# A change to a kernel

A Trainium2 kernel in raw Bass. Each change is traced through the code before it is run; then its result is given, and at the end why.

## The inputs

From the reference program:

~~~python
D_MODEL = 1024
BATCH = 1
SEQ = 512
DEPTH = 1
DEC_BATCH = 1
DEC_SEQ = 64
PAST_LEN = 512
CHUNK = 64
SSM_WIDTH = D_MODEL
SSM_GROUP = 16
SSM_GROUPS = SSM_WIDTH // SSM_GROUP
SSM_STATE = 64
N_HEADS = 16
HEAD_DIM = 64
N_KV_HEADS = 4
Q_PER_KV = N_HEADS // N_KV_HEADS
ATT_WIDTH = N_HEADS * HEAD_DIM
KV_WIDTH = N_KV_HEADS * HEAD_DIM
WINDOW = 128
WIN_CHUNKS = WINDOW // CHUNK
N_MEM = 256
X_HEADS = 4
X_HEAD_DIM = D_MODEL // X_HEADS
X_WIDTH = X_HEADS * X_HEAD_DIM
D_FF = 4 * D_MODEL
EPS = 1e-6
NEG_INF = -1e30
OFF_Q = SSM_WIDTH
OFF_K = OFF_Q + ATT_WIDTH
OFF_V = OFF_K + KV_WIDTH
OFF_GS = OFF_V + KV_WIDTH
OFF_GA = OFF_GS + D_MODEL
IN_WIDTH = OFF_GA + D_MODEL
kernel_name = "hybrid_s5_swa_streaming_step"
~~~

The reference program's inputs, by name, type and shape:

~~~text
x_prompt: float32 [1, 512, 1024]
x_sample: float32 [1, 64, 1024]
mem_prompt: float32 [1, 256, 1024]
cache_win_k: float32 [1, 1, 128, 4, 64]
cache_win_v: float32 [1, 1, 128, 4, 64]
state_ssm_re: float32 [1, 1, 64, 64]
state_ssm_im: float32 [1, 1, 64, 64]
cache_mem_k: float32 [1, 1, 256, 4, 256]
cache_mem_v: float32 [1, 1, 256, 4, 256]
norm_mix_pre: float32 [1, 1024]
norm_mix_post: float32 [1, 1024]
w_in: float32 [1, 1024, 4608]
ssm_a_re: float32 [1, 64, 64]
ssm_a_im: float32 [1, 64, 64]
ssm_log_dt: float32 [1, 64]
ssm_b_re: float32 [1, 64, 64, 16]
ssm_b_im: float32 [1, 64, 64, 16]
ssm_c_re: float32 [1, 64, 16, 64]
ssm_c_im: float32 [1, 64, 16, 64]
ssm_d: float32 [1, 1024]
w_glu: float32 [1, 1024, 1024]
attn_sinks: float32 [1, 16]
p_ssm: float32 [1, 1024, 1024]
p_att: float32 [1, 1024, 1024]
w_out: float32 [1, 1024, 1024]
norm_x_pre: float32 [1, 1024]
norm_x_post: float32 [1, 1024]
norm_mem: float32 [1, 1024]
w_xq: float32 [1, 1024, 1024]
w_xk: float32 [1, 1024, 1024]
w_xv: float32 [1, 1024, 1024]
w_xo: float32 [1, 1024, 1024]
norm_ff_pre: float32 [1, 1024]
norm_ff_post: float32 [1, 1024]
w_ff1: float32 [1, 1024, 4096]
w_ff2: float32 [1, 4096, 1024]
~~~

## The kernel

This version passes the check below. Parts that the changes do not touch are left out, as marked.

~~~python
import math
from contextlib import ExitStack
import concourse.bass as bass
from concourse import mybir
F32 = mybir.dt.float32
F32R = mybir.dt.float32r
I32 = mybir.dt.int32
ACT = mybir.ActivationFunctionType
ALU = mybir.AluOpType
AX = mybir.AxisListType
P = 128
D = 1024
KT = D // P
TP, TS = 512, 64
TT = TP + TS
HT = TT // 2
EPS = 1e-6
NMEM = 256
CH = 64
NKV, HD = 4, 64
KV = NKV * HD
PAIRS = 32
SB = 4
NB = TT // SB
# ... lines 25 to 31 left out
T_Z, T_PATT, T_GLU, T_PSSM, T_WOUT = 0, 36, 44, 52, 60
T_XK, T_XV, T_XQ, T_XO, T_FF = 68, 76, 84, 92, 100
QUARTERS = 4
T_END = T_FF + 16 * QUARTERS
AHEAD = 3
SSM_SLABS = {m: list(range(12 + 4 * m, 16 + 4 * m)) for m in range(-1, 5)}
SSM_SLABS[5], SSM_SLABS[6] = [32, 33], [34, 35]
G_MIX_PRE, G_MIX_POST, G_X_PRE, G_X_POST, G_MEM, G_FF_PRE, G_FF_POST, G_D = range(8)
# ... lines 40 to 43 left out
        self.eng, self.sem, self.base, self.k, self.i, self.per = eng, sem, 0, 0, None, 0
# ... lines 45 to 55 left out
def build(nc, a):
    ds = bass.ds
    ctx = ExitStack()
    with ctx:
        def at(off, name, shape, dt=F32):
            with ExitStack() as s:
                if off:
                    s.enter_context(nc.sbuf_tensor(f"below_{name}", [P, off // 4], F32))
                return s.enter_context(nc.sbuf_tensor(name, shape, dt))
# ... lines 65 to 67 left out
        N0 = W0 + 10 * KT * P * 4
        Z0 = N0 + 5 * TT * 4
        S0 = Z0 + 20 * TT * 4
        ident = at(0, "ident", [P, P])
        ones = at(512, "ones", [P, P])
        gains = at(1024, "gains", [P, 64])
        eps = at(1280, "eps", [P, 1])
# ... lines 75 to 84 left out
        rden = at(3712, "rden", [P, 2, 8])
        esink = at(3776, "esink", [P, 2, 8])
# ... lines 87 to 92 stand in the diff
        wraw = [at(W0 + s * 4096, f"wraw{s}", [P, KT, P]) for s in range(2)]
        wH = [at(W0 + (2 + s) * 4096, f"wH{s}", [P, KT, P], F32R) for s in range(4)]
# ... lines 95 to 101 stand in the diff
        xin = at(Q0, "xin", [P, 5, D])
        xn = at(Z0, "xn", [P, 2, D])
        xsq = [at(X0 + i * 4096, f"xsq{i}", [P, D]) for i in range(4)] + [at(N0, "xsq4", [P, D])]
# ... lines 105 to 144 left out
        bias = nxt("bias", [P, 8, 192])
# ... lines 146 to 151 left out
        ks = nxt("ks", [P, 2, 192])
# ... lines 153 to 157 left out
        cidi = at(S0, "cidi", [P, NB], I32)
        m1 = at(Q0, "m1", [P, KT, TT])
        bH = at(S0, "bH", [P, KT, TT], F32R)
        bL = at(S0 + KT * TT * 4, "bL", [P, KT, TT], F32R)
        gate = at(S0 + 36864, "gate", [P, 2, TT])
        gsig = at(S0 + 36864 + 2 * TT * 4, "gsig", [P, 2, TT])
# ... lines 164 to 170 stand in the diff
        mkT = at(S0 + 16384, "mkT", [P, KT, NMEM])
        smk = at(S0 + 24576, "smk", [P, 2, D])
        mvT = at(S0 + 32768, "mvT", [P, 2, NMEM])
        smkT = at(Q0, "smkT", [P, KT, NMEM])
        smv = at(Q0 + 8192, "smv", [P, 2, D])
        xq = at(Z0, "xq", [P, KT, TT])
        pc = [at(S0 + 32768 + b * 4096, f"pc{b}", [P, 4, NMEM]) for b in range(2)]
        ptc = at(S0 + 40960, "ptc", [P, 4, 2, P])
        yst = at(S0, "yst", [P, 5, D])
        gp = ctx.enter_context(nc.psum_tensor("gp", [P, 4, 512], F32))
        sp_ = ctx.enter_context(nc.psum_tensor("sp", [P, 4, 512], F32))
        x_copy = nc.dram_tensor("x_scratch", (P, KT * TT), F32).ap()
        gates = nc.dram_tensor("gates_scratch", (16, P, TT), F32).ap()
        def sem(name):
            return ctx.enter_context(nc.semaphore(name))
# ... lines 186 to 205 left out
        wl_done = sem("wl_done")
        gemm_done = sem("gemm_done")
        evac_act = sem("evac_act")
        evac_dve = sem("evac_dve")
        in_h = sem("in_h")
        in_l = sem("in_l")
        raw_ready = sem("raw_ready")
# ... lines 213 to 221 left out
        xt_cp = sem("xt_cp")
        g_ps = sem("g_ps")
# ... lines 224 to 230 stand in the diff
        disc_a = sem("disc_a")
        coef_ready = sem("coef_ready")
# ... lines 233 to 286 left out
        x_done = sem("x_done")
        yt_ps = sem("yt_ps")
        yt_cp = sem("yt_cp")
# ... lines 290 to 292 left out
        w_of = {n: a[n][0].rearrange("(k p) c -> p k c", p=P)
                for n in ("w_in", "p_att", "w_glu", "p_ssm", "w_out", "w_xk", "w_xv", "w_xq", "w_xo", "w_ff1")}
# ... lines 295 to 303 stand in the diff
            def load_w(t, s, src):
                if not isinstance(t, int) or t >= 2:
                    sp.wait_ge(wl_done, t - 1)
                sp.dma_start(wraw[s][:], src).then_inc(w_loaded[s], 16)
            for i, (t0, n) in enumerate(tok):
                src = a["x_prompt"][0, t0:t0 + n, :] if i < 4 else a["x_sample"][0]
                sp.dma_start(xin[0:n, i, :], src).then_inc(x_loaded[i], 16)
# ... lines 311 to 315 left out
            for i, name in enumerate(("ssm_a_re", "ssm_a_im", None, "state_ssm_re", "state_ssm_im")):
                if name:
                    src = a[name][0] if len(a[name].shape) == 3 else a[name][0, 0]
                    sp.dma_start(st5[:, i, :], src.rearrange("(r g) p -> r (g p)", g=2)).then_inc(st5_loaded, 16)
# ... lines 320 to 335 left out
            for t0, name in ((T_PATT, "p_att"), (T_GLU, "w_glu"), (T_PSSM, "p_ssm"), (T_WOUT, "w_out"), (T_XK, "w_xk"),
                             (T_XV, "w_xv"), (T_XQ, "w_xq"), (T_XO, "w_xo")):
                for j in range(8):
                    load_w(t0 + j, j % 2, w_of[name][:, :, j * P:(j + 1) * P])
                    if t0 == T_PATT and j >= 3:
                        load_gate = j - 3
                        if load_gate == 0:
                            for s in range(2):
                                sp.wait_ge(gate_stored[s], 16 * 8)
                            sp.wait_ge(att_done, 9)
                            sp.wait_ge(y_ps, 8)
                            sp.dma_start(x[:].rearrange("p k c -> p (k c)"), x_copy).then_inc(x_back, 16)
                        if load_gate >= 2:
                            sp.wait_ge(gsig_ready, load_gate - 1)
                        sp.dma_start(gate[:, load_gate % 2], gates[8 + load_gate]).then_inc(gate_loaded[load_gate % 2], 16)
                    if t0 == T_GLU and j < 7:
                        n = 5 + j
                        sp.wait_ge(gsig_ready, n - 1)
                        sp.dma_start(gate[:, n % 2], gates[8 + n if n < 8 else n - 8]).then_inc(gate_loaded[n % 2], 16)
                    if (t0 == T_PSSM and j >= 6) or (t0 == T_WOUT and j < 2):
# ... lines 356 to 366 stand in the diff
                        sp.wait_ge(gemm_done, T_XK)
                        sp.dma_start(smk[:], a["cache_mem_k"][0, 0].rearrange("(m p) h d -> p m (h d)", p=P)).then_inc(smk_loaded, 16)
                        sp.dma_start(smv[:], a["cache_mem_v"][0, 0].rearrange("(m p) h d -> p m (h d)", p=P)).then_inc(smv_loaded, 16)
            with sp.Fori(0, QUARTERS) as q:
                for j in range(8):
                    load_w(T_FF + 16 * q + j, j % 2, w_of["w_ff1"][:, :, ds(1024 * q + j * P, P)])
                for j in range(8):
                    load_w(T_FF + 8 + 16 * q + j, j % 2, w_ff2[:, ds(8 * q, 8), j * P:(j + 1) * P])
            for h in range(2):
                sp.wait_ge(yt_cp, 4 * (h + 1))
                c = slice(512 * h, 512 * (h + 1))
                sp.dma_start(a["y_prompt"][0].rearrange("(t p) c -> p t c", p=P)[:, :, c], yst[:, 0:4, c]).then_inc(stored, 16)
                sp.dma_start(a["y_sample"][0][:, c], yst[0:TS, 4, c]).then_inc(stored, 16)
            sp.wait_ge(stored, 16 * 6)
            sp.wait_ge(state_stored, 16 * 8)
            sp.wait_ge(mem_stored, 16 * 2)
        @block.gpsimd
        def _(pool):
# ... lines 385 to 479 left out
            def queries(n, b):
                if not isinstance(n, int) or n >= 2:
                        pool.wait_ge(s_ps, n - 1)
                for half in range(2):
                    for par in range(2):
                        src = z[64 * par:64 * par + 64, 8:16, ds(CH * n, CH)] \
                            .rearrange("p (s h j) q -> p h s j q", s=2, j=2)[:, half]
                        dst = qc[b][64 * half:64 * half + 64].rearrange("p (s h a) j q -> p h a s j q", s=2, h=2)[:, half, par]
                        last = g.tensor_copy(dst, src)
                        if (half, par) != (1, 1):
                            seq(last)
                last.then_inc(qc_ready, 1)
# ... lines 492 to 497 stand in the diff
            s_ = nc.scalar
            def split_h(t, j):
                w, s = j % 2, j % 4
                act.wait_ge(w_loaded[w], 8 * (t - w) + 16)
                if not isinstance(t, int) or t >= 4:
                    act.wait_ge(gemm_done, t - 3)
                s_.activation(wH[s][:], wraw[w][:], ACT.Copy).then_inc(wh_done, 1)
            def result(j):
                return gp[:, 2 * (j % 2):2 * (j % 2) + 2, 0:HT]
            def halves(ap):
                return ap.rearrange("p (h c) -> p h c", h=2)
# ... lines 509 to 517 left out
            def row_h(i):
                t0, n = tok[i]
# ... lines 520 to 523 left out
                last.then_inc(xh_done, 1) if i < 4 else last.then_inc(in_h, KT)
# ... lines 525 to 527 left out
            s_.activation(gains[:], sp_[:, 3, 0:64], ACT.Copy).then_inc(g_cp, 1)
            act.wait_ge(g_cp, 1)
            for i in range(5):
                row_h(i)
                if i < 3:
                    row_root(i + 2)
# ... lines 534 to 549 stand in the diff
                act.wait_ge(raw_ready, n_raw[0])
                s_.activation(dst, src, ACT.Copy).then_inc(in_h, 1)
            def evac_z(t, j):
                act.wait_ge(gemm_done, t + 1)
                dst = halves(z[:, t, :]) if isinstance(t, int) else halves(z[:, ds(t, 1), :].rearrange("p o c -> p (o c)"))
                s_.activation(dst, result(j), ACT.Copy).then_inc(evac_act, 1)
            for t in range(8):
                split_h(t + AHEAD, t + AHEAD)
                if t == 0:
                    act.wait_ge(st_ps, 1)
                    s_.activation(dz[:, 0:5, :], sp_[:, 3, 0:160].rearrange("p (i r) -> p i r", i=5), ACT.Copy).then_inc(st_cp, 1)
                if t == 1:
                    act.wait_ge(st_ps, 2)
                    for c in range(2):
                        for q in range(2):
                            src = sp_[0:64, 2 * c + q, :].rearrange("p (r g k) -> p g r k", g=2, k=16)
# ... lines 566 to 579 left out
                for i in {3: (0, 1), 4: (2, 3), 5: (4,)}.get(t, ()):
                    t0, n = tok[i]
                    for kh in range(2):
                        act.wait_ge(xt_ps, 2 * i + kh + 1)
                        src = sp_[:, (2 * i + kh) % 4, :].rearrange("p (k c) -> p k c", k=4)[:, :, 0:n]
# ... lines 585 to 591 left out
            def u_build(m, b):
# ... lines 593 to 595 left out
                for j in range(PB):
                    src = z[32 * j:32 * j + 32, ds(m, 1), :].rearrange("p o (c s) -> p (o s) c", s=SB)
# ... lines 598 to 628 left out
            with nc.allow_non_contiguous_dma(reason="16 sinks, once"):
                for j in range(2):
                    src = a["attn_sinks"][0].rearrange("(r j p) -> j r p", j=2, p=2)[j]
# ... lines 632 to 717 left out
            def mem_norm(i):
                act.wait_ge(mem_loaded[i], 16)
                if i == 1:
                    act.wait_ge(mm_ps, 1)
                seq(s_.activation(memn[:], memr[:], ACT.Square, accum_out=memss[:, i:i + 1]))
                s_.activation(memss[:, 2 + i:3 + i], memss[:, i:i + 1], ACT.Sqrt, bias=eps[:, 0:1], scale=1.0 / D) \
                  .then_inc(mn_ready, 1)
            def mem_cut(i):
                act.wait_ge(mm_ps, i + 1)
                for k in range(KT):
                    last = s_.activation(mmH[:, k, i * P:(i + 1) * P], sp_[:, 2 + k // 4, (k % 4) * P:(k % 4 + 1) * P],
                                         ACT.Copy, scale=gains[:, 8 * G_MEM + k:8 * G_MEM + k + 1])
                last.then_inc(mmh_done, 1)
            for j in range(8):
                t = T_WOUT + j
                split_h(t + AHEAD, j + AHEAD)
# ... lines 734 to 744 stand in the diff
                if t >= T_XV + 2:
                    act.wait_ge(kvt_ps, t - T_XK - 1)
                dst = mkT[:, j, :] if t < T_XV else mvT[:, j % 2, :]
                s_.activation(dst, gp[:, 2 * (j % 2), 0:NMEM], ACT.Copy).then_inc(evac_act, 1)
# ... lines 749 to 763 stand in the diff
                              sp_[:, 2 + i % 2, :].rearrange("p (k c) -> p k c", k=2), ACT.Copy).then_inc(smk_cp, 1)
            act.wait_ge(kvt_cp, 16)
# ... lines 766 to 775 stand in the diff
                if i >= 2:
                    act.wait_ge(xpt_ps, 2 * i - 2)
                for h in range(4):
                    last = s_.activation(pc[i % 2][0:n, h, :], gp[0:n, 2 * (i % 2) + h // 2, (h % 2) * NMEM:(h % 2 + 1) * NMEM],
                                         ACT.Exp, bias=negm[0:n, i % 2, h:h + 1], scale=1.0 / 16,
                                         accum_out=den[0:n, i % 2, h:h + 1])
                last.then_inc(xp_ready, 1)
            def cross_out(i):
                t0, n = tok[i]
# ... lines 785 to 787 left out
                s_.activation(ptc[:, 0:2, :, 0:n].rearrange("p h m q -> p (h m) q"),
                              sp_[:, 0, :].rearrange("p (i q) -> p i q", i=4)[:, :, 0:n], ACT.Copy).then_inc(xpt_cp, 1)
                act.wait_ge(xpt_ps, 2 * i + 2)
                s_.activation(ptc[:, 2:4, :, 0:n].rearrange("p h m q -> p (h m) q"),
                              sp_[:, 1, :].rearrange("p (i q) -> p i q", i=4)[:, :, 0:n], ACT.Copy).then_inc(xpt_cp, 1)
# ... lines 793 to 795 left out
                s_.activation(aH[:, :, t0:t0 + n].rearrange("p (b k) q -> p b k q", b=2),
                              sp_[:, 2:4, :].rearrange("p b (k q) -> p b k q", k=4)[:, :, :, 0:n], ACT.Copy).then_inc(ca_h, 1)
# ... lines 798 to 800 left out
                cross_out(i)
# ... lines 802 to 830 stand in the diff
            ff(QUARTERS - 1, True)
            root(5)
# ... lines 833 to 840 stand in the diff
            v = nc.vector
            def split_l(t, j):
                w, s = j % 2, j % 4
                dve.wait_ge(wh_done, t + 1)
                v.tensor_tensor(wL[s][:], wraw[w][:], wH[s][:], ALU.subtract).then_inc(wl_done, 1)
            def result(j):
                return gp[:, 2 * (j % 2):2 * (j % 2) + 2, 0:HT]
            def halves(ap):
                return ap.rearrange("p (h c) -> p h c", h=2)
            n_in = [0]
            def cut_l(dst, src, h):
                n_in[0] += 1
                dve.wait_ge(in_h, n_in[0])
                v.tensor_tensor(dst, src, h, ALU.subtract).then_inc(in_l, 1)
# ... lines 855 to 864 left out
            def row_l(i):
                t0, n = tok[i]
# ... lines 867 to 873 left out
                last.then_inc(xl_done, 1) if i < 4 else last.then_inc(in_l, KT)
# ... lines 875 to 881 left out
            n_in[0] = KT
            split_l(2, 2)
            dve.wait_ge(st5_loaded, 80)
            v.tensor_copy(st5[:, 2, :].rearrange("r (g p) -> r g p", g=2),
# ... lines 886 to 918 stand in the diff
                seq(v.tensor_tensor(out, x0, x1, op))
            for t in range(8):
                split_l(t + AHEAD, t + AHEAD)
# ... lines 922 to 1139 left out
            for j in range(8):
# ... lines 1141 to 1144 left out
                dve.wait_ge(evac_dve, 8 + j + 1)
                dve.wait_ge(in_l, n_in[0])
                v.tensor_tensor(raw[:, j % 2], sq[:, j % 2], m1[:, j, :], ALU.add).then_inc(raw_ready, 1)
                cut_l(bL[:, j, :], raw[:, j % 2], bH[:, j, :])
            def mem_scale(i):
                dve.wait_ge(mn_ready, i + 1)
                seq(v.reciprocal(memss[:, 4 + i:5 + i], memss[:, 2 + i:3 + i]))
                v.tensor_scalar(memn[:], memr[:], memss[:, 4 + i:5 + i], None, ALU.mult).then_inc(memr_used, 1)
            def mem_cut(i):
                dve.wait_ge(mmh_done, i + 1)
                for k in range(KT):
                    c = slice(i * P, (i + 1) * P)
                    last = v.scalar_tensor_tensor(mmL[:, k, c], sp_[:, 2 + k // 4, (k % 4) * P:(k % 4 + 1) * P],
                                                  gains[:, 8 * G_MEM + k:8 * G_MEM + k + 1], mmH[:, k, c],
                                                  ALU.mult, ALU.subtract)
# ... lines 1160 to 1169 stand in the diff
                v.tensor_copy(dst[:, :, (i % 8) * P:(i % 8 + 1) * P],
                              sp_[:, 2 + i % 2, 0:2 * P].rearrange("p (m c) -> p m c", m=2)).then_inc(kvt_cp, 1)
            split_l(T_XK + 3, 3)
            def beside_post(k):
# ... lines 1174 to 1190 stand in the diff
                if i:
                    dve.wait_ge(xm_ready, i)
                if i >= 2:
                    dve.wait_ge(xp_ready, i - 1)
                ps = gp[0:n, 2 * (i % 2):2 * (i % 2) + 2, :].rearrange("p b (h c) -> p b h c", h=2)
# ... lines 1196 to 1207 left out
            for i in range(5):
# ... lines 1209 to 1212 left out
                t0, n = tok[i]
                dve.wait_ge(ca_h, i + 1)
                c = slice(t0, t0 + n)
                v.tensor_tensor(aL[:, :, c].rearrange("p (b k) q -> p b k q", b=2),
                                sp_[:, 2:4, :].rearrange("p b (k q) -> p b k q", k=4)[:, :, :, 0:n],
                                aH[:, :, c].rearrange("p (b k) q -> p b k q", b=2), ALU.subtract).then_inc(ca_l, 1)
            for j in range(8):
                split_l(T_XO + j + AHEAD, j + AHEAD)
# ... lines 1221 to 1238 stand in the diff
                        split_l(t + AHEAD, j + AHEAD)
                    dve.wait_ge(gemm_done, t + 1)
                    v.tensor_tensor(halves(o[:, j, :]), halves(o[:, j, :]), result(j), ALU.add).then_inc(evac_dve, 1)
# ... lines 1242 to 1249 stand in the diff
            tr = nc.tensor.transpose
            def gemm(t, j, xh, xl, free, ready=None, cols=((0, HT), (HT, HT))):
                pe.wait_ge(wl_done, t + 1)
                if free is not None:
                    pe.wait_ge(*free)
                s, b = j % 4, 2 * (j % 2)
                for k in range(KT):
                    if ready is not None:
                        pe.wait_ge(in_l, ready + k + 1)
                    for w, y in ((wH[s], xh), (wH[s], xl), (wL[s], xh)):
                        for h, (c0, n) in enumerate(cols):
                            last = mm(gp[:, b + h, 0:n], w[:, k, :], y[:, k, c0:c0 + n],
                                      start=(k == 0 and w is wH[s] and y is xh),
                                      stop=(k == KT - 1 and w is wL[s]))
                last.then_inc(gemm_done, 1)
            pe.wait_ge(const_ready, 1)
            pe.wait_ge(vecs_loaded, 128)
            tr(sp_[:, 3, 0:64], vecs[:], ident[0:64, 0:64]).then_inc(g_ps, 1)
            for i, (t0, n) in enumerate(tok):
# ... lines 1269 to 1272 left out
                    pe.wait_ge(xl_done, i - 1)
                for k in range(KT):
# ... lines 1275 to 1287 stand in the diff
            for t in range(8):
                z_slab(t, t, IN_X0 if t == 0 else None)
# ... lines 1290 to 1345 left out
            def outputs(m, b, last_one=False):
# ... lines 1347 to 1349 left out
                for j in range(PB):
                    dst = sp_[:, j // 2, (j % 2) * NB:(j % 2 + 1) * NB]
# ... lines 1352 to 1422 left out
            def band_step(n, b, wide, narrow, v_wide, v_narrow, scores):
# ... lines 1424 to 1449 left out
                for i in range(8):
                    dst = sp_[:, 2, i * HD:(i + 1) * HD]
# ... lines 1452 to 1473 left out
            for j in range(8):
                free = (s_read, 9) if j < 2 else (evac_dve, j - 1)
                gemm(T_PATT + j, j, aH, aL, free, IN_ATT if j == 0 else None)
            for j in range(8):
                free = (evac_dve, 8 + j - 1) if j < 2 else (evac_act, ACT_BEFORE[T_GLU] + j - 1)
                gemm(T_GLU + j, j, bH, bL, free, IN_Y if j == 0 else None)
            for j in range(8):
                free = (evac_act, ACT_BEFORE[T_PSSM] + j - 1) if j < 2 else (evac_dve, 8 + j - 1)
                gemm(T_PSSM + j, j, aH, aL, free, IN_Y2 if j == 0 else None)
            def mem_turn(i):
                pe.wait_ge(memr_used, i + 1)
                if i:
                    pe.wait_ge(mml_done, i)
                for k in range(KT):
                    last = tr(sp_[:, 2 + k // 4, (k % 4) * P:(k % 4 + 1) * P], memn[:, k * P:(k + 1) * P], ident[:])
                last.then_inc(mm_ps, 1)
# ... lines 1490 to 1500 stand in the diff
                    pe.wait_ge(kvt_cp, i - 1)
                src = mkT[:, i, :] if i < 8 else mvT[:, i % 2, :]
                for m in range(2):
                    last = tr(sp_[:, 2 + i % 2, m * P:(m + 1) * P], src[:, m * P:(m + 1) * P], ident[:])
                last.then_inc(kvt_ps, 1)
            pe.wait_ge(mml_done, 2)
            for j in range(16):
# ... lines 1508 to 1515 stand in the diff
                if i < 2:
                    pe.wait_ge(kvt_cp, 15 + i)
                else:
                    pe.wait_ge(smk_cp, i - 1)
                for k in range(2):
                    for m in range(2):
                        c = (2 * i + k) * P
# ... lines 1523 to 1534 stand in the diff
                    for d in range(2):
                        last = mm(gp[0:n, 2 * (i % 2) + h // 2, (h % 2) * NMEM:(h % 2 + 1) * NMEM],
                                  xq[:, 2 * h + d, t0:t0 + n], keys[:, 2 * h + d, :], start=(d == 0), stop=(d == 1))
# ... lines 1538 to 1566 left out
            pe.wait_ge(ca_l, 5)
            pe.wait_ge(xp_ready, 5)
# ... lines 1569 to 1599 stand in the diff
        "cache_mem_k", "cache_mem_v", "norm_mix_pre", "norm_mix_post", "w_in", "ssm_a_re", "ssm_a_im", "ssm_log_dt",
        "ssm_b_re", "ssm_b_im", "ssm_c_re", "ssm_c_im", "ssm_d", "w_glu", "attn_sinks", "p_ssm", "p_att", "w_out",
# ... lines 1602 to 1623 left out
~~~

## The check

Each version is built for the chip and then run in the instruction-level simulator with its race detector on. The run must end, and the outputs must be finite and agree with the reference within bounds. A version can fail by a data race, a semaphore race, a deadlock, NaN or inf, wrong values, a read of memory that it has not written, or a refusal by the build. The simulator fills memory that was never written with NaN and refuses most reads of bytes that still belong to an earlier tile.

## Change 1, to the kernel above

~~~diff
--- before.py
+++ after.py
@@ -87,6 +87,7 @@
         memss = at(3840, "memss", [P, 8])
         mxw = at(3872, "mxw", [P, 8])
         xss = at(3904, "xss", [P, 3, 8])
+        rms = at(4032, "rms", [P, 2, 8])
         x = at(X0, "x", [P, KT, TT])
         aH = at(A0, "aH", [P, KT, TT], F32R)
         aL = at(A0 + KT * TT * 4, "aL", [P, KT, TT], F32R)
@@ -95,7 +96,7 @@
         wL = [at(W0 + (6 + s) * 4096, f"wL{s}", [P, KT, P], F32R) for s in range(4)]
         sq = at(N0, "sq", [P, 2, TT])
         raw = at(N0 + 2 * TT * 4, "raw", [P, 2, TT])
-        rstd = at(N0 + 4 * TT * 4, "rstd", [P, TT])
+        acc = at(N0 + 4 * TT * 4, "acc", [P, TT])
         z = at(Z0, "z", [P, 20, TT])
         Q0 = Z0 + 8 * TT * 4
         K0 = Z0 + 16 * TT * 4
@@ -164,7 +165,8 @@
         o = at(Z0, "o", [P, KT, TT])
         mmH = at(K0, "mmH", [P, KT, NMEM], F32R)
         mmL = at(S0 + 36864, "mmL", [P, KT, NMEM], F32R)
-        memr = at(S0 + 45056, "memr", [P, D])
+        memr = at(S0 + 46080, "memr", [P, D])
+        rs = at(S0 + 50176, "rs", [P, TT])
         memn = at(N0 + 2 * TT * 4, "memn", [P, D])
         mk = at(S0, "mk", [P, 2, D])
         mv = at(S0 + 8192, "mv", [P, 2, D])
@@ -224,7 +226,14 @@
         g_cp = sem("g_cp")
         sq_ready = sem("sq_ready")
         sq_used = sem("sq_used")
+        x4_used = sem("x4_used")
+        sum_ps = sem("sum_ps")
         root_ready = sem("root_ready")
+        rinv_ready = sem("rinv_ready")
+        rstd_ps = sem("rstd_ps")
+        rs_ready = sem("rs_ready")
+        o_zero = sem("o_zero")
+        x_part = sem("x_part")
         st_ps = sem("st_ps")
         st_cp = sem("st_cp")
         disc_v = sem("disc_v")
@@ -295,9 +304,14 @@
         w_ff2 = a["w_ff2"][0].rearrange("(k p) c -> p k c", p=P)
         tok = [(i * P, min(P, TT - i * P)) for i in range(5)]
         IN_X0, IN_ATT, IN_Y, IN_Y2, IN_MIX, IN_X1, IN_X2, IN_FF = (8 * n for n in range(8))
-        ACT_BEFORE = {T_Z: 0, T_PATT: 36, T_GLU: 36, T_PSSM: 44, T_WOUT: 44, T_XK: 52, T_XQ: 68, T_XO: 76, T_FF: 76}
-        DVE_BEFORE = {T_Z: 0, T_PATT: 0, T_GLU: 8, T_PSSM: 8, T_WOUT: 16, T_XK: 16, T_XQ: 16, T_XO: 16, T_FF: 24}
-        N_SQ = 8
+        N_RAW = 16
+        ACT_BEFORE = {T_Z: 0, T_PATT: 36, T_GLU: 36, T_PSSM: 44, T_WOUT: 44, T_XK: 52, T_XQ: 68}
+        DVE_BEFORE = {T_Z: 0, T_PATT: 0, T_GLU: 8, T_PSSM: 8, T_WOUT: 16, T_XK: 16, T_XQ: 16, T_XO: 24, T_FF: 32}
+        TG = 96
+        NTG = TT // TG
+        ADDS = {1: 0, 2: 7, 3: 14, 5: 21}
+        XD = {1: 0, 3: 8, 5: 16}
+        SQUARES = {1: 0, 2: 8, 3: 16, 4: 24, 5: 32}
         block = ctx.enter_context(nc.Block())
         @block.sync
         def _(sp):
@@ -356,11 +370,9 @@
                         n = (6 + j if t0 == T_PSSM else 14 + j)
                         sp.wait_ge(gsig_ready, n - 1)
                         sp.dma_start(gate[:, n % 2], gates[n - 8]).then_inc(gate_loaded[n % 2], 16)
-                    if t0 == T_WOUT and j in (3, 6):
-                        i = j // 3 - 1
-                        if i == 0:
-                            sp.wait_ge(evac_dve, 16)
-                        else:
+                    if t0 == T_WOUT and j in (0, 3):
+                        i = j // 3
+                        if i == 1:
                             sp.wait_ge(memr_used, 1)
                         sp.dma_start(memr[:], a["mem_prompt"][0, i * P:(i + 1) * P, :]).then_inc(mem_loaded[i], 16)
                     if t0 == T_XK and j == 4:
@@ -492,6 +504,20 @@
                 pool.wait_ge(qc_ready, n + 1)
             for n in range(9):
                 queries(n, n % 2)
+            def sum_squares(n):
+                for k in range(1, KT):
+                    pool.wait_ge(sq_ready, SQUARES[n] + k + 1)
+                    g.tensor_tensor(acc[:], acc[:], sq[:, k % 2], ALU.add).then_inc(sq_used, 1)
+                    pool.wait_ge(sq_used, ADDS[n] + k)
+            sum_squares(1)
+            sum_squares(2)
+            sum_squares(3)
+            for k in range(KT):
+                pool.wait_ge(x_part, k + 1)
+                g.tensor_tensor(x[:, k, :], x[:, k, :], raw[:, k % 2, :], ALU.add).then_inc(x_done, 1)
+            pool.wait_ge(x_done, 16)
+            g.memset(o[:], 0.0).then_inc(o_zero, 1)
+            sum_squares(5)
         @block.scalar
         def _(act):
             seq = Chain(act, act_seq)
@@ -534,16 +560,28 @@
                 if i in (1, 2):
                     split_h(i - 1, i - 1)
             split_h(2, 2)
-            n_sq = [0]
-            def square(src, k):
-                if n_sq[0] >= 2:
-                    act.wait_ge(sq_used, n_sq[0] - 1)
+            def square(n, src, k):
+                if k == 0:
+                    if n > 1:
+                        act.wait_ge(sum_ps, n - 1)
+                    s_.activation(acc[:], src, ACT.Square).then_inc(sq_ready, 1)
+                else:
+                    if k > 2:
+                        act.wait_ge(sq_used, ADDS[n] + k - 2)
+                    s_.activation(sq[:, k % 2], src, ACT.Square).then_inc(sq_ready, 1)
+            def square_for_pe(src, k):
+                if k >= 2:
+                    act.wait_ge(x4_used, k - 1)
                 s_.activation(sq[:, k % 2], src, ACT.Square).then_inc(sq_ready, 1)
-                n_sq[0] += 1
             def root(n):
-                act.wait_ge(sq_used, 8 * n)
-                s_.activation(halves(rstd[:]), sp_[:, 0:2, 0:HT], ACT.Sqrt, bias=eps[:, 0:1], scale=1.0 / D) \
+                act.wait_ge(sum_ps, n)
+                s_.activation(rms[0:TG, 0, 0:NTG], sp_[0:TG, 0, HT:HT + NTG], ACT.Sqrt, bias=eps[0:TG, 0:1], scale=1.0 / D) \
                   .then_inc(root_ready, 1)
+            def keep_rstd(n, i):
+                act.wait_ge(rstd_ps, n)
+                s_.activation(halves(rs[:]), sp_[:, 0:2, 0:HT], ACT.Copy).then_inc(rs_ready, 1)
+            def cut_x(gain, k):
+                s_.activation(aH[:, k, :], x[:, k, :], ACT.Copy, scale=gains[:, 8 * gain + k:8 * gain + k + 1]).then_inc(in_h, 1)
             n_raw = [0]
             def cut_h(dst, src):
                 n_raw[0] += 1
@@ -734,11 +772,11 @@
                 act.wait_ge(gemm_done, t + 1)
                 s_.activation(halves(o[:, j, :]), result(j), ACT.Copy).then_inc(evac_act, 1)
                 act.wait_ge(evac_act, ACT_BEFORE[T_WOUT] + j + 1)
-                square(o[:, j, :], j)
+                square(1, o[:, j, :], j)
+                if j in (0, 3):
+                    mem_norm(j // 3)
                 if j in (2, 5):
-                    mem_norm(j // 3)
-                if j in (4, 7):
-                    mem_cut((j - 4) // 3)
+                    mem_cut(j // 3)
             root(1)
             def evac_mem(t, j):
                 act.wait_ge(gemm_done, t + 1)
@@ -749,15 +787,15 @@
             for j in range(16):
                 t = T_XK + j
                 split_h(t + AHEAD, j + AHEAD)
-                if 1 <= j <= KT:
-                    act.wait_ge(x_done, j)
-                    square(x[:, j - 1, :], j - 1)
                 evac_mem(t, j % 8)
-                if j == KT:
+                if 2 <= j < 2 + KT:
+                    act.wait_ge(x_done, j - 1)
+                    cut_x(G_X_PRE, j - 2)
+                    square(2, x[:, j - 2, :], j - 2)
+                if j == 12:
                     root(2)
-                if j > KT:
-                    cut_h(aH[:, j - KT - 1, :], raw[:, (j - KT - 1) % 2, :])
-            cut_h(aH[:, KT - 1, :], raw[:, (KT - 1) % 2, :])
+                if j == 14:
+                    keep_rstd(2, 1)
             for i in range(4):
                 act.wait_ge(smk_ps, i + 1)
                 s_.activation(smkT[:, 2 * i:2 * i + 2, :],
@@ -766,10 +804,7 @@
             act.dma_start(a["mem_k_prompt"][0, 0].rearrange("(m p) h d -> p m (h d)", p=P), mk[:]).then_inc(mem_stored, 16)
             act.dma_start(a["mem_v_prompt"][0, 0].rearrange("(m p) h d -> p m (h d)", p=P), mv[:]).then_inc(mem_stored, 16)
             for j in range(8):
-                t = T_XQ + j
-                split_h(t + AHEAD, j + AHEAD)
-                act.wait_ge(gemm_done, t + 1)
-                s_.activation(halves(xq[:, j, :]), result(j), ACT.Copy).then_inc(evac_act, 1)
+                split_h(T_XQ + j + AHEAD, j + AHEAD)
             def cross_soft(i):
                 n = tok[i][1]
                 act.wait_ge(xm_ready, i + 1)
@@ -802,29 +837,30 @@
             for j in range(8):
                 split_h(T_XO + j + AHEAD, j + AHEAD)
                 act.wait_ge(evac_dve, DVE_BEFORE[T_XO] + j + 1)
-                square(o[:, j, :], j)
+                square(3, o[:, j, :], j)
             root(3)
             for k in range(KT):
                 act.wait_ge(x_done, 8 + k + 1)
-                square(x[:, k, :], k)
+                cut_x(G_FF_PRE, k)
+                square_for_pe(x[:, k, :], k)
             root(4)
-            for k in range(KT):
-                cut_h(aH[:, k, :], raw[:, k % 2, :])
+            keep_rstd(4, 2)
             def ff(q, last_one):
                 for j in range(8):
                     t = T_FF + 16 * q + j
                     split_h(t + AHEAD, j + AHEAD)
-                    act.wait_ge(gemm_done, t + 1)
-                    s_.activation(halves(raw[:, j % 2]), result(j), ACT.Relu).then_inc(evac_act, 1)
-                    act.wait_ge(raw_ready, n_raw[0] + 8 * q + j + 1)
+                    act.wait_ge(evac_dve, DVE_BEFORE[T_FF] + 16 * q + j + 1)
+                    act.wait_ge(in_l, IN_FF + 8 * q + j - 1)
+                    s_.activation(sq[:, j % 2], raw[:, j % 2], ACT.Square).then_inc(raw_ready, 1)
+                    act.wait_ge(raw_ready, N_RAW + 8 * q + j + 1)
                     s_.activation(bH[:, j, :], sq[:, j % 2], ACT.Copy).then_inc(in_h, 1)
                 for j in range(8):
                     t = T_FF + 8 + 16 * q + j
                     if not last_one or j + AHEAD < 8:
                         split_h(t + AHEAD, j + AHEAD)
                     if last_one:
-                        act.wait_ge(evac_dve, DVE_BEFORE[T_FF] + 8 * q + j + 1)
-                        square(o[:, j, :], j)
+                        act.wait_ge(evac_dve, DVE_BEFORE[T_FF] + 16 * q + 8 + j + 1)
+                        square(5, o[:, j, :], j)
             act.wait_ge(mem_stored, 16 * 2)
             with act.Fori(0, QUARTERS - 1) as q:
                 ff(q, False)
@@ -833,8 +869,8 @@
             for k in range(KT):
                 act.wait_ge(yt_ps, k + 1)
                 s_.activation(yst[:, 0:4, k * P:(k + 1) * P],
-                              sp_[:, 2 * (k % 2), :].rearrange("p (t c) -> p t c", t=4), ACT.Copy)
-                s_.activation(yst[0:TS, 4, k * P:(k + 1) * P], sp_[0:TS, 2 * (k % 2) + 1, 0:P], ACT.Copy).then_inc(yt_cp, 1)
+                              gp[:, 2 * (k % 2), :].rearrange("p (t c) -> p t c", t=4), ACT.Copy)
+                s_.activation(yst[0:TS, 4, k * P:(k + 1) * P], gp[0:TS, 2 * (k % 2) + 1, 0:P], ACT.Copy).then_inc(yt_cp, 1)
         @block.vector
         def _(dve):
             seq = Chain(dve, dve_seq)
@@ -886,33 +922,41 @@
                           dz[0:PAIRS, 31, 0:2].unsqueeze(2).broadcast_to([PAIRS, 2, 64])).then_inc(dt_ready, 1)
             def inverse(n):
                 dve.wait_ge(root_ready, n)
-                seq(v.reciprocal(rstd[:], rstd[:]))
-            def apply(gain, k):
-                v.scalar_tensor_tensor(raw[:, k % 2, :], x[:, k, :], gains[:, 8 * gain + k:8 * gain + k + 1], rstd[:],
-                                       ALU.mult, ALU.mult).then_inc(raw_ready, 1)
-            def pre_norm(n, gain, between=None):
+                v.reciprocal(rms[0:TG, 1, 0:NTG], rms[0:TG, 0, 0:NTG]).then_inc(rinv_ready, 1)
+            def scaled(n, gain, k):
+                return v.scalar_tensor_tensor(halves(raw[:, k % 2, :]), halves(o[:, k, :]),
+                                              gains[:, 8 * gain + k:8 * gain + k + 1], sp_[:, 0:2, 0:HT], ALU.mult, ALU.mult)
+            def cut_x(gain, k):
+                n_in[0] += 1
+                dve.wait_ge(in_h, n_in[0])
+                v.scalar_tensor_tensor(aL[:, k, :], x[:, k, :], gains[:, 8 * gain + k:8 * gain + k + 1], aH[:, k, :],
+                                       ALU.mult, ALU.subtract).then_inc(in_l, 1)
+            def post_norm(n, gain, pre, between=None):
                 inverse(n)
-                for k in range(KT + 1):
-                    if k < KT:
-                        if k >= 2:
-                            dve.wait_ge(in_l, n_in[0])
-                        apply(gain, k)
-                    if k:
-                        cut_l(aL[:, k - 1, :], raw[:, (k - 1) % 2, :], aH[:, k - 1, :])
-                    if between:
-                        between(k)
-            def post_norm(n, gain, between=None):
-                inverse(n)
+                dve.wait_ge(rstd_ps, n)
                 for k in range(KT):
                     if k >= 2:
-                        dve.wait_ge(x_done, 8 * (n // 2) + k - 1)
-                    seq(v.scalar_tensor_tensor(raw[:, k % 2, :], o[:, k, :], gains[:, 8 * gain + k:8 * gain + k + 1],
-                                               rstd[:], ALU.mult, ALU.mult))
+                        dve.wait_ge(x_done, XD[n] + k - 1)
+                    seq(scaled(n, gain, k))
                     if n == 1 and k == 0:
                         dve.wait_ge(x_back, 16)
                     v.tensor_tensor(x[:, k, :], x[:, k, :], raw[:, k % 2, :], ALU.add).then_inc(x_done, 1)
+                    if pre is not None and k:
+                        cut_x(pre, k - 1)
                     if between:
                         between(k)
+                if pre is not None:
+                    cut_x(pre, KT - 1)
+            def post_norm_with_pool(n, gain, pre):
+                inverse(n)
+                dve.wait_ge(rstd_ps, n)
+                for k in range(KT):
+                    if k >= 2:
+                        dve.wait_ge(x_done, XD[n] + k - 1)
+                    scaled(n, gain, k).then_inc(x_part, 1)
+                    if k:
+                        cut_x(pre, k - 1)
+                cut_x(pre, KT - 1)
             def d(i):
                 return dz[:, i]
             def tt(out, x0, x1, op):
@@ -1160,10 +1204,10 @@
                 last.then_inc(mml_done, 1)
             for j in range(8):
                 split_l(T_WOUT + j + AHEAD, j + AHEAD)
+                if j in (0, 3):
+                    mem_scale(j // 3)
                 if j in (2, 5):
-                    mem_scale(j // 3)
-                if j in (4, 7):
-                    mem_cut((j - 4) // 3)
+                    mem_cut(j // 3)
             def kv_out(i):
                 dve.wait_ge(kvt_ps, i + 1)
                 dst = mk if i < 8 else mv
@@ -1174,17 +1218,20 @@
                 split_l(T_XK + k + 1 + AHEAD, k + 1 + AHEAD)
                 if k:
                     kv_out(k - 1)
-            def beside_pre(k):
-                if k < 7:
-                    split_l(T_XK + k + 9 + AHEAD, k + 9 + AHEAD)
-                    kv_out(k + 8)
-                    if k == 6:
-                        kv_out(15)
-            post_norm(1, G_MIX_POST, beside_post)
-            kv_out(7)
-            pre_norm(2, G_X_PRE, beside_pre)
+            post_norm(1, G_MIX_POST, G_X_PRE, beside_post)
+            for j in range(9, 16):
+                split_l(T_XK + j + AHEAD, j + AHEAD)
+                kv_out(j - 2)
+                if j == 12:
+                    inverse(2)
+            kv_out(14)
+            kv_out(15)
+            dve.wait_ge(rs_ready, 1)
             for j in range(8):
-                split_l(T_XQ + j + AHEAD, j + AHEAD)
+                t = T_XQ + j
+                split_l(t + AHEAD, j + AHEAD)
+                dve.wait_ge(gemm_done, t + 1)
+                v.tensor_tensor(halves(xq[:, j, :]), result(j), halves(rs[:]), ALU.mult).then_inc(evac_dve, 1)
             def cross_max(i):
                 n = tok[i][1]
                 dve.wait_ge(xs_ps, i + 1)
@@ -1221,18 +1268,23 @@
                 dve.wait_ge(gemm_done, T_XO + j + 1)
                 v.tensor_copy(halves(o[:, j, :]), result(j)).then_inc(evac_dve, 1)
             dve.wait_ge(evac_dve, DVE_BEFORE[T_FF])
-            post_norm(3, G_X_POST)
-            pre_norm(4, G_FF_PRE)
-            seq(v.memset(o[:], 0.0))
+            post_norm_with_pool(3, G_X_POST, G_FF_PRE)
+            inverse(4)
+            dve.wait_ge(o_zero, 1)
+            dve.wait_ge(rs_ready, 2)
             def ff(q, last_one):
+                def finish(j):
+                    dve.wait_ge(in_h, n_in[0] + 8 * q + j + 1)
+                    v.tensor_tensor(bL[:, j, :], sq[:, j % 2], bH[:, j, :], ALU.subtract).then_inc(in_l, 1)
                 for j in range(8):
                     t = T_FF + 16 * q + j
+                    dve.wait_ge(gemm_done, t + 1)
+                    if j >= 2:
+                        dve.wait_ge(raw_ready, N_RAW + 8 * q + j - 1)
+                    v.scalar_tensor_tensor(halves(raw[:, j % 2]), result(j), 0.0, halves(rs[:]), ALU.max, ALU.mult) \
+                     .then_inc(evac_dve, 1)
                     split_l(t + AHEAD, j + AHEAD)
-                    dve.wait_ge(evac_act, ACT_BEFORE[T_FF] + 8 * q + j + 1)
-                    dve.wait_ge(in_l, n_in[0] + 8 * q + j)
-                    v.tensor_tensor(sq[:, j % 2], raw[:, j % 2], raw[:, j % 2], ALU.mult).then_inc(raw_ready, 1)
-                    dve.wait_ge(in_h, n_in[0] + 8 * q + j + 1)
-                    v.tensor_tensor(bL[:, j, :], sq[:, j % 2], bH[:, j, :], ALU.subtract).then_inc(in_l, 1)
+                    finish(j)
                 for j in range(8):
                     t = T_FF + 8 + 16 * q + j
                     if not last_one or j + AHEAD < 8:
@@ -1242,8 +1294,8 @@
             with dve.Fori(0, QUARTERS - 1) as q:
                 ff(q, False)
             ff(QUARTERS - 1, True)
-            dve.wait_ge(evac_dve, DVE_BEFORE[T_FF] + 8 * QUARTERS)
-            post_norm(5, G_FF_POST)
+            dve.wait_ge(evac_dve, DVE_BEFORE[T_FF] + 16 * QUARTERS)
+            post_norm(5, G_FF_POST, None)
         @block.tensor
         def _(pe):
             mm = nc.tensor.matmul
@@ -1275,13 +1327,23 @@
                     last = tr(sp_[:, (2 * i + k // 4) % 4, (k % 4) * P:(k % 4) * P + n], xn[0:n, i % 2, k * P:(k + 1) * P],
                               ident[0:n, 0:n])
                 last.then_inc(xnt_ps, 1)
-            n_sq = [0]
-            def stats(k):
-                n_sq[0] += 1
-                pe.wait_ge(sq_ready, n_sq[0])
-                for h in range(2):
-                    last = mm(sp_[:, h, 0:HT], ones[:], sq[:, k % 2, h * HT:(h + 1) * HT], start=(k == 0), stop=(k == KT - 1))
-                last.then_inc(sq_used, 1)
+            def sums(n):
+                pe.wait_ge(sq_used, ADDS[n] + KT - 1)
+                for i in range(NTG):
+                    last = mm(sp_[0:TG, 0, HT + i:HT + i + 1], acc[:, i * TG:(i + 1) * TG], ones[:, 0:1], start=True, stop=True)
+                last.then_inc(sum_ps, 1)
+            def sum_on_pe(n, k):
+                pe.wait_ge(sq_ready, SQUARES[n] + k + 1)
+                for i in range(NTG):
+                    last = mm(sp_[0:TG, 0, HT + i:HT + i + 1], sq[:, k % 2, i * TG:(i + 1) * TG], ones[:, 0:1],
+                              start=(k == 0 and i == 0), stop=(k == KT - 1 and i == NTG - 1), skip_group_check=True)
+                last.then_inc(x4_used, 1) if k < KT - 1 else last.then_inc(sum_ps, 1)
+            def spread(n):
+                pe.wait_ge(rinv_ready, n)
+                for i in range(NTG):
+                    last = mm(sp_[:, i // 3, (i % 3) * TG:(i % 3 + 1) * TG], rms[0:TG, 1, i:i + 1].broadcast_to([TG, P]),
+                              ident[0:TG, 0:TG], start=True, stop=True)
+                last.then_inc(rstd_ps, 1)
             def z_slab(t, j, ready=None):
                 free = None if isinstance(t, int) and t < 2 else (evac_act, t - 1)
                 gemm(t, j, aH, aL, free, ready)
@@ -1490,11 +1552,8 @@
             for j in range(8):
                 free = (evac_dve, 16 + j - 1) if j < 2 else (evac_act, ACT_BEFORE[T_WOUT] + j - 1)
                 gemm(T_WOUT + j, j, bH, bL, free, IN_MIX if j == 0 else None)
-                if j:
-                    stats(j - 1)
-                if j in (3, 6):
-                    mem_turn(j // 3 - 1)
-            stats(7)
+                if j in (1, 4):
+                    mem_turn(j // 3)
             def kv_turn(i):
                 pe.wait_ge(evac_act, ACT_BEFORE[T_XK] + i + 1)
                 if i >= 2:
@@ -1508,8 +1567,10 @@
                 gemm(T_XK + j, j, mmH, mmL, (evac_act, ACT_BEFORE[T_XK] + j - 1), None, ((0, NMEM),))
                 if j:
                     kv_turn(j - 1)
-                if 1 <= j <= KT:
-                    stats(j - 1)
+                if j in (0, 12):
+                    sums(1 if j == 0 else 2)
+                if j in (1, 13):
+                    spread(1 if j == 1 else 2)
             kv_turn(15)
             pe.wait_ge(smk_loaded, 16)
             for i in range(4):
@@ -1523,12 +1584,13 @@
                         last = tr(sp_[:, 2 + i % 2, (2 * k + m) * P:(2 * k + m + 1) * P], smk[:, m, c:c + P], ident[:])
                 last.then_inc(smk_ps, 1)
             for j in range(8):
-                gemm(T_XQ + j, j, aH, aL, (evac_act, ACT_BEFORE[T_XQ] + j - 1), IN_X1 if j == 0 else None)
+                free = (evac_act, ACT_BEFORE[T_XQ] + j - 1) if j < 2 else (evac_dve, DVE_BEFORE[T_XQ] + j - 1)
+                gemm(T_XQ + j, j, aH, aL, free, IN_X1 if j == 0 else None)
             def cross_scores(i):
                 t0, n = tok[i]
                 keys = mkT if i < 4 else smkT
                 if i < 2:
-                    pe.wait_ge(evac_act, ACT_BEFORE[T_XO])
+                    pe.wait_ge(evac_dve, DVE_BEFORE[T_XO])
                 else:
                     pe.wait_ge(xp_ready, i - 1)
                 for h in range(4):
@@ -1569,31 +1631,64 @@
             for j in range(8):
                 free = None if j < 2 else (evac_dve, DVE_BEFORE[T_XO] + j - 1)
                 gemm(T_XO + j, j, aH, aL, free)
-                if j:
-                    stats(j - 1)
-            stats(7)
-            for k in range(KT):
-                stats(k)
+            sums(3)
+            spread(3)
+            def parts(t, j, xh, xl, ks):
+                s, b = j % 4, 2 * (j % 2)
+                for k in ks:
+                    for w, y in ((wH[s], xh), (wH[s], xl), (wL[s], xh)):
+                        for h in range(2):
+                            last = mm(gp[:, b + h, 0:HT], w[:, k, :], y[:, k, h * HT:(h + 1) * HT],
+                                      start=(k == 0 and w is wH[s] and y is xh),
+                                      stop=(k == KT - 1 and w is wL[s]))
+                if ks[-1] == KT - 1:
+                    last.then_inc(gemm_done, 1)
+            def begin(t, s):
+                pe.wait_ge(wl_done, t + 1)
+                pe.wait_ge(evac_dve, DVE_BEFORE[T_FF] + s - 1)
+            def ff_first(q, sums_too):
+                t = T_FF + 16 * q
+                for j in range(2):
+                    begin(t + j, 16 * q + j)
+                for k in range(KT):
+                    pe.wait_ge(in_l, IN_X2 + k + 1)
+                    for j in range(2):
+                        parts(t + j, j, aH, aL, [k])
+                    if sums_too:
+                        sum_on_pe(4, k)
             def ff(q, last_one):
-                for j in range(8):
-                    free = (evac_dve, DVE_BEFORE[T_FF] + 8 * q + j - 1) if j < 2 else (evac_act, ACT_BEFORE[T_FF] + 8 * q + j - 1)
-                    gemm(T_FF + 16 * q + j, j, aH, aL, free, IN_FF - 8 if j == 0 else None)
-                for j in range(8):
-                    free = (evac_act, ACT_BEFORE[T_FF] + 8 * q + 8 + j - 1) if j < 2 else (evac_dve, DVE_BEFORE[T_FF] + 8 * q + j - 1)
-                    gemm(T_FF + 8 + 16 * q + j, j, bH, bL, free, IN_FF + 8 * q if j == 0 else None)
-                    if last_one and j:
-                        stats(j - 1)
-            with pe.Fori(0, QUARTERS - 1) as q:
+                t = T_FF + 16 * q
+                for j in range(2, 8):
+                    begin(t + j, 16 * q + j)
+                    parts(t + j, j, aH, aL, range(KT))
+                for j in range(2):
+                    begin(t + 8 + j, 16 * q + 8 + j)
+                    for k in range(KT - 2):
+                        if j == 0:
+                            pe.wait_ge(in_l, IN_FF + 8 * q + k + 1)
+                        parts(t + 8 + j, j, bH, bL, [k])
+                for j in range(2):
+                    for k in (KT - 2, KT - 1):
+                        if j == 0:
+                            pe.wait_ge(in_l, IN_FF + 8 * q + k + 1)
+                        parts(t + 8 + j, j, bH, bL, [k])
+                for j in range(2, 8):
+                    begin(t + 8 + j, 16 * q + 8 + j)
+                    parts(t + 8 + j, j, bH, bL, range(KT))
+            ff_first(0, True)
+            spread(4)
+            ff(0, False)
+            with pe.Fori(1, QUARTERS) as q:
+                ff_first(q, False)
                 ff(q, False)
-            ff(QUARTERS - 1, True)
-            stats(7)
-            pe.wait_ge(root_ready, 5)
+            sums(5)
+            spread(5)
             for k in range(KT):
                 pe.wait_ge(x_done, 16 + k + 1)
                 if k >= 2:
                     pe.wait_ge(yt_cp, k - 1)
                 for i, (t0, n) in enumerate(tok):
-                    dst = sp_[0:n, 2 * (k % 2) + i // 4, (i % 4) * P:(i % 4 + 1) * P]
+                    dst = gp[0:n, 2 * (k % 2) + i // 4, (i % 4) * P:(i % 4 + 1) * P]
                     last = tr(dst, x[:, k, t0:t0 + n], ident[:])
                 last.then_inc(yt_ps, 1)
 _INS = ["x_prompt", "x_sample", "mem_prompt", "cache_win_k", "cache_win_v", "state_ssm_re", "state_ssm_im",
~~~

### Trace

1. Hunks in order.
- SBUF: `rms` new at 4032; `rstd` becomes `acc` on the same bytes; `memr` moves to S0+46080; `rs` new at S0+50176.
- Semaphores `x4_used, sum_ps, rinv_ready, rstd_ps, rs_ready, o_zero, x_part`; new count tables; `memr` loads move to `T_WOUT` j=0 and 3.
- Pool: `sum_squares`, residual adds into `x`, a memset of `o`.
- ACT: `square`, `square_for_pe`, `root`, `keep_rstd`, `cut_x`; the FF squaring moves here; output copies read `gp`.
- DVE: `inverse`, `scaled`, `cut_x`, two post-norms; xq evacuation and FF relu with `rs`.
- PE: `sums`, `sum_on_pe`, `spread` in `sp_` banks 0 and 1; FF interleaved by `parts`; final transposes into `gp`.

2. Space. `xss` ends at 3904+96=4000, and `rms` takes 4032..4096. `mmL` ends at S0+45056 and `gsig` at S0+41472+4608=S0+46080, where `memr` starts; `memr` ends at S0+50176, where `rs` (2304 bytes) starts. X0 and A0 are not printed. If X0 is 4096 and blocks are packed, S0 = 4096+18432+36864+40960+11520+46080 = 157952, and the top is 210432 against about 212,800 usable.

3. Memory norm moved earlier. Does `mem_norm(0)` at j=0 overwrite `raw` through `memn`? ACT first waits `gemm_done` 61, and that gemm waited for all eight `in_l` of `IN_MIX`, so the `raw` readers have finished. At j=3 `mem_norm(1)` waits `mm_ps` 1; `mem_turn(0)` follows gemm 61 on PE and needs `memr_used` 1, which DVE gives at j=0. The chain has no cycle.

4. Square sums on Pool. ACT k=0 writes `acc`, k=1 `sq[1]`, k=2 `sq[0]`, and k=3 waits `ADDS[n]+1`. Pool waits `SQUARES[n]+k+1` and after each add waits its own count. The totals are 7 adds per sum (0, 7, 14, 21) and 8 squares (0, 8, 16, 24, 32), which match the tables. The next sum waits `sum_ps` n-1, which follows PE's read of `acc`.

5. Arithmetic of `sums` and `spread`. `acc[:, 96i:96i+96]` as stationary against `ones[:, 0:1]` gives 96 token sums in column 288+i of bank 0. `spread` multiplies a broadcast of the reciprocal column by the 96-wide identity, so column c of block i gets token 96i+c; three blocks fill columns 0..287 of each bank. In `sum_on_pe` only k=0, i=0 has start. The Trainium skill's PSUM page says this clears the bits of the whole bank for the written quadrants, so the other five columns overwrite first and accumulate later. The sums are right.

6. XK phase. PE j=0 runs `sums(1)`, ACT `root(1)` then `split_h(T_XK+3)`, DVE its split and `inverse(1)`, PE j=1 `spread(1)`. At ACT j=2, `x_done` 1 is met by DVE k=0. At j=9 ACT handles k=7; DVE then waits at `cut_x(7)` having split through T_XK+11, and gemm T_XK+9 needs only 10 splits. At j=12 `sums(2)` needs `sq_used` 14, already reached; `inverse(2)` comes after `kv_out(10)`, so PE's `kv_turn(12)` gets its `kvt_cp` 11. No hang appears.

7. Does `sums(2)` write bank 0 while DVE still reads it in `scaled(1, …)`? It waits 14 adds, which need `x_done` 8, set after the last `scaled`. That one is ordered. `keep_rstd(2)` is closed against cross-attention by `dve.wait_ge(rs_ready, 1)` and PE's wait on `evac_dve` 24.

8. Does the same hold for norm 4? `post_norm_with_pool(3)` reads `sp_[:, 0:2, 0:HT]` for every k from 0 to 7. Meanwhile PE has left `spread(3)` and is in `ff_first(0, True)`. Its trip k=0 waits `in_l` 49, set by DVE's `cut_x(0)`, issued right after `scaled(1)`; it then runs 12 matmuls into `gp` and `sum_on_pe(4, 0)`, waiting `sq_ready` 25, which ACT gives after `x_done` 9. That matmul writes `sp_[0:96, 0, 288..293]`: bank 0, quadrants 0 to 2.

9. What orders it against `scaled(2)` to `scaled(7)`? DVE at k=2 waits only `x_done` 9, at k=7 `x_done` 14; neither depends on PE. PE at k waits `in_l` 48+k+1, implying `scaled(k+1)` finished, but nothing about `scaled(k+2)` or later. So PE writes bank 0 at k=0 while DVE may be reading bank 0 in `scaled(2)`, and so on to k=5 against `scaled(7)`. ACT's `x4_used` wait holds back only ACT, with two trips of slack. The columns are disjoint (288..293 against 0..287), but the PSUM page says that two engines in one bank and quadrant collide whatever the address, and that disjoint columns still raise the error.

10. Rest of norm 4. `spread(4)` follows `inverse(4)`, after all `scaled`. Pool's `x` adds wait `x_part`; the `o` memset waits `x_done` 16, hence every `scaled`. `x_done` passes from DVE to Pool to DVE in ordered blocks.

11. FF. `begin(t, s)` waits `evac_dve` 32+s-1, matching the two-deep `gp` rotation and 16 increments per quarter. `bH` is rewritten only after an `evac_dve` that follows the previous quarter's gemms. DVE waits `raw_ready` 16+8q+j-1 before reusing `raw`; the 16 rests partly on lines left out. No cycle shows.

12. Tail. Transposes go into `gp`, while `spread(5)` stays in `sp_` 0 and 1, so no bank is shared there. `gp` is free by the `evac_dve` chain behind `x_done` 17.

13. Weighing. Values, counts and waits hold. The one open pair is PE's `sum_on_pe(4, k)` writing bank 0 against DVE's `scaled(3, …, k+2)` reading it, unordered in six trips. The forecast is a race, by PSUM bank conflict; the doubt is whether the detector counts disjoint columns of one bank.

Verdict before the run: it fails with a data race (chance of passing: 22 in 100).

### Result

The version failed with a data race.

~~~text
PsumBankConflict: PSUM bank conflict (core 0): PE WRITE(sp) and the earlier DVE READ(sp) both use PSUM bank 4, partitions 0-31, and nothing orders them: the earlier instruction is DVE instruction #835 and engine PE is only synchronized with DVE instructions through #834.
Prior Instruction I-4389 : DVE TensorScalarPtr wait:S[x_done]>=9 out=[dt.float32@raw_set:[[1152, 128], [1, 576]]] in=[dt.float32@o_set+1152:[[4608, 128], [1, 576]], dt.float32@gains_set+26:[[64, 128], [1, 1]], dt.float32@sp_set:[[2048, 128], [512, 2], [1, 288]]] op0=AluOpType.mult reverse0=False op1=AluOpType.mult reverse1=False apply_transpose=False is_tensor_scalar_addr=False is_scalar_tensor_tensor=True is_tensor_tensor_scan=False negate_second_output=False  update:S[x_part]++1
Current Instruction I-10310 :  PE Matmult wait:S[sq_ready]>=25 out=[dt.float32@sp_set+288:[[2048, 96], [1, 1]]] in=[dt.float32@ones_set:[[128, 128], [1, 1]], dt.float32@sq_set:[[1152, 128], [1, 96]]] start_tensor_calc=True stop_tensor_calc=False tile_size=(128, 128) tile_position=(0, 0) 
~~~

## Trying a fix

Step 9 found this. PE I-10310, `wait:S[sq_ready]>=25`, is `sum_on_pe(4, 0)`; DVE I-4389, `wait:S[x_done]>=9`, is `scaled(3, gain, 2)`, #835. PE is ordered only through #834. The partial sums need a bank outside `sp_[:, 0:2]`; waiting instead would undo the overlap.

~~~diff
--- before.py
+++ after.py
@@ -576,5 +576,5 @@
             def root(n):
                 act.wait_ge(sum_ps, n)
-                s_.activation(rms[0:TG, 0, 0:NTG], sp_[0:TG, 0, HT:HT + NTG], ACT.Sqrt, bias=eps[0:TG, 0:1], scale=1.0 / D) \
+                s_.activation(rms[0:TG, 0, 0:NTG], sp_[0:TG, 2 if n == 4 else 0, HT:HT + NTG], ACT.Sqrt, bias=eps[0:TG, 0:1], scale=1.0 / D) \
                   .then_inc(root_ready, 1)
             def keep_rstd(n, i):
@@ -1336,5 +1336,5 @@
                 pe.wait_ge(sq_ready, SQUARES[n] + k + 1)
                 for i in range(NTG):
-                    last = mm(sp_[0:TG, 0, HT + i:HT + i + 1], sq[:, k % 2, i * TG:(i + 1) * TG], ones[:, 0:1],
+                    last = mm(sp_[0:TG, 2, HT + i:HT + i + 1], sq[:, k % 2, i * TG:(i + 1) * TG], ones[:, 0:1],
                               start=(k == 0 and i == 0), stop=(k == KT - 1 and i == NTG - 1), skip_group_check=True)
                 last.then_inc(x4_used, 1) if k < KT - 1 else last.then_inc(sum_ps, 1)
~~~

Only norm 4 moves, writer and `root(4)` together, to `sp_` bank 2. Its last readers are the cross-attention copies, and PE waits `ca_l` 5 before the `T_XO` gemms. `spread(4)` still writes banks 0 and 1 after `inverse(4)`, behind every `scaled`. No count or space total changes. The first start flag clears bank 2 alone. The main risk is a later fault in the feed-forward counts or the tail, hidden until now. Chance of passing: 84 in 100.

The patched version passed the check.

The run confirms that the only reported conflict is gone and that counts, waits and values hold together. The patched version was not run on a chip. The patch cures the fault: the six partial-sum trips stay beside `scaled`, with no added wait and nothing of the change given up. The two edits work as one, writer and reader of bank 2, and no other place needs mending.

## Why change 1 failed

The deciding rule is the Trainium skill's PSUM page: two engines in one bank and quadrant at the same time collide whatever the columns. Before the change, the post-norm read its factor from `rstd` in SBUF, so its multiplies read no PSUM while PE summed the next norm's squares. By the same page, a real overlap on the chip raises `PSUM_COLLISION` and mostly gives wrong reads, so results on a chip could be wrong.

The trace in hindsight. The forecast was right. Steps 8 and 9 decided it: `in_l` 49, `sq_ready` 25, `x_done` 9 and six trips all recount. Step 9 is false in "holds back only ACT". ACT's `cut_x` for k follows `square_for_pe` for k-1, so `x4_used` reaches DVE through `in_h`: from k=5 each `scaled` follows `x4_used` k-4. Hence "neither depends on PE" fails for `x_done` 14. The order is too late: `sum_on_pe(4, k)` can still meet `scaled` of k+2 to k+4. Step 6's "already reached" for 14 adds is unproved; the wait may be met only later, which does no harm. Step 2's total assumes X0 and packing; step 11 rests partly on left-out lines, and the patched version passed with both as they stand. The doubt whether disjoint columns count is settled: they do.

To carry over. When a change makes one engine read a factor from PSUM throughout a loop, list every access by another engine to that bank and quadrant, at any column, and find the wait that orders each trip.
